# A change to a kernel

A Trainium2 kernel in Tile. Each change is traced through the code before it is run; then its result is given, and at the end why.

## The inputs

From the reference program:

~~~python
D_MODEL = 2048
BATCH = 1
SEQ = 512
DEPTH = 1
HEAD_DIM = 128
ATTN_WIDTH = D_MODEL // 2
ATTN_HEADS = ATTN_WIDTH // HEAD_DIM
POOL_WIDTH = D_MODEL // 2
POOL_WINDOWS = (2, 4, 8, 16)
POOL_GROUPS = len(POOL_WINDOWS)
POOL_GROUP_WIDTH = POOL_WIDTH // POOL_GROUPS
DILATED_PATTERNS = ((128, 1), (512, 4), (2048, 16))
SUB_BLOCK = 128
D_FF = 4 * D_MODEL
ROPE_THETA = 10000.0
LN_EPS = 1e-5
DEEPNORM_ALPHA = (2.0 * DEPTH) ** 0.25
DEEPNORM_BETA = (8.0 * DEPTH) ** -0.25
IN_SPLITS = (ATTN_WIDTH, 2 * ATTN_WIDTH, 3 * ATTN_WIDTH, 3 * ATTN_WIDTH + POOL_WIDTH,
             3 * ATTN_WIDTH + POOL_WIDTH + D_MODEL)
IN_WIDTH = 3 * ATTN_WIDTH + POOL_WIDTH + 2 * D_MODEL
kernel_name = "dilated_attn_pool_gated_hybrid_deepnorm"
_drawn_inputs = setup_inputs
def setup_inputs(seed: int = 0) -> dict:
    key = jax.random.key(seed)
    ks = jax.random.split(key, 20)
    f32 = jnp.float32
    def nrm(k, shape, fan_in, gain=1.0):
        return jax.random.normal(k, shape, f32) * (gain * fan_in ** -0.5)
    x = jax.random.normal(ks[0], (BATCH, SEQ, D_MODEL), f32)
    positions = (jnp.arange(SEQ, dtype=jnp.int32)[None, :]
                 + jax.random.randint(ks[1], (BATCH, 1), 0, 1024, dtype=jnp.int32))
    w_in = jnp.concatenate([
        nrm(ks[2], (DEPTH, D_MODEL, 2 * ATTN_WIDTH), D_MODEL),
        nrm(ks[3], (DEPTH, D_MODEL, ATTN_WIDTH), D_MODEL, DEEPNORM_BETA),
        nrm(ks[4], (DEPTH, D_MODEL, POOL_WIDTH), D_MODEL),
        nrm(ks[5], (DEPTH, D_MODEL, 2 * D_MODEL), D_MODEL),
    ], axis=-1)
    w_pool = nrm(ks[6], (DEPTH, POOL_GROUPS, POOL_GROUP_WIDTH, POOL_GROUP_WIDTH), POOL_GROUP_WIDTH)
    pool_scale = 1.0 + 0.1 * jax.random.normal(ks[7], (DEPTH, POOL_WIDTH), f32)
    w_branch_attn = nrm(ks[8], (DEPTH, ATTN_WIDTH, D_MODEL), ATTN_WIDTH, DEEPNORM_BETA)
    w_branch_pool = nrm(ks[9], (DEPTH, POOL_WIDTH, D_MODEL), POOL_WIDTH, DEEPNORM_BETA)
    w_out = nrm(ks[10], (DEPTH, D_MODEL, D_MODEL), D_MODEL, DEEPNORM_BETA)
    ln_mix_g = 1.0 + 0.05 * jax.random.normal(ks[11], (DEPTH, D_MODEL), f32)
    ln_mix_b = 0.02 * jax.random.normal(ks[12], (DEPTH, D_MODEL), f32)
    w_ff1 = nrm(ks[13], (DEPTH, D_MODEL, D_FF), D_MODEL, DEEPNORM_BETA)
    w_ff2 = nrm(ks[14], (DEPTH, D_FF, D_MODEL), D_FF, DEEPNORM_BETA)
    ln_ff_g = 1.0 + 0.05 * jax.random.normal(ks[15], (DEPTH, D_MODEL), f32)
    ln_ff_b = 0.02 * jax.random.normal(ks[16], (DEPTH, D_MODEL), f32)
    return {"x": x, "positions": positions, "w_in": w_in, "w_pool": w_pool,
            "pool_scale": pool_scale, "w_branch_attn": w_branch_attn,
            "w_branch_pool": w_branch_pool, "w_out": w_out, "ln_mix_g": ln_mix_g,
            "ln_mix_b": ln_mix_b, "w_ff1": w_ff1, "w_ff2": w_ff2,
            "ln_ff_g": ln_ff_g, "ln_ff_b": ln_ff_b}
def setup_inputs(seed=0):
    import zlib
    import numpy as np
    out = dict(_drawn_inputs(seed))
    spreads = {}
    factors = {'pool_scale': 4.09, 'w_branch_attn': 3.165, 'ln_mix_b': 2.89, 'ln_ff_b': 2.902}
    for name, (base, spread) in spreads.items():
        noise = np.random.default_rng([zlib.crc32(name.encode()), seed]).standard_normal(out[name].shape)
        drawn = base * np.exp(spread * noise) if base else spread * noise
        out[name] = __import__('jax').numpy.asarray(drawn.astype(out[name].dtype))
    for name, factor in factors.items():
        out[name] = (out[name] * factor).astype(out[name].dtype)
    return out
~~~

## The kernel

This version passes the check below.

~~~python
from contextlib import ExitStack
import numpy as np
import concourse.bass as bass
import concourse.tile as tile
from concourse import mybir
from concourse._compat import with_exitstack
F32 = mybir.dt.float32
F32R = mybir.dt.float32r
I32 = mybir.dt.int32
AF = mybir.ActivationFunctionType
OP = mybir.AluOpType
PSUM = bass.MemoryType.PSUM
P = 128
S = 512
DM = 2048
HD = 128
NH = 8
AW = 1024
PW = 1024
DFF = 8192
WINDOWS = (2, 4, 8, 16)
PATTERNS = ((128, 1), (512, 4), (2048, 16))
THETA = 10000.0
EPS = 1e-5
ALPHA = 2.0 ** 0.25
SCALE = HD ** -0.5
NEG = -3.0e38
TWO_PI = 2.0 * np.pi
KK = 2
C_MADD, C_CNT, C_ID, C_RC, C_IF, C_W = 0, 512, 1024, 1152, 1216, 1217
def shape_constants():
    c = np.zeros((P, C_W), np.float32)
    q = np.arange(P)[:, None]
    for blk in range(4):
        dist = P * (3 - blk) + q - np.arange(P)[None, :]
        cnt = np.zeros((P, P), np.float32)
        for window, dilation in PATTERNS:
            cnt += (dist >= 0) & (dist % dilation == 0) & (dist <= window)
        c[:, C_CNT + blk * P:C_CNT + (blk + 1) * P] = cnt
        c[:, C_MADD + blk * P:C_MADD + (blk + 1) * P] = np.where(cnt > 0, 0.0, NEG)
    c[:, C_ID:C_ID + P] = np.eye(P)
    for g, w in enumerate(WINDOWS):
        c[:, C_RC + 16 * g:C_RC + 16 * g + 16] = 1.0 / np.minimum(np.arange(1, 17), w)
    half = HD // 2
    f = np.float64(THETA) ** (-np.arange(half, dtype=np.float64) / half)
    c[:, C_IF] = np.concatenate([f, f])
    return c
class Group:
    def __init__(self, w, nk, mode, act, evac, toks=(0, 4), side=()):
        self.w, self.nk, self.mode, self.act, self.evac = w, nk, mode, act, evac
        self.toks, self.side = toks, list(side)
        self.before = None
        self.ps = None
        self.keep = None
@with_exitstack
def decoder_layer(ctx: ExitStack, tc: tile.TileContext, x, positions, w_in, w_pool, pool_scale,
                  w_branch_attn, w_branch_pool, w_out, ln_mix_g, ln_mix_b, w_ff1, w_ff2,
                  ln_ff_g, ln_ff_b, consts, vectors, out):
    nc = tc.nc
    G = ctx.enter_context(tc.tile_pool(name="G", bufs=1))
    PS = ctx.enter_context(tc.tile_pool(name="PS", bufs=1, space=PSUM))
    ctx.enter_context(tc.manual_schedule())
    cst = G.tile([P, C_W], F32, name="cst")
    vec = G.tile([P, 40], F32, name="vec")
    psc, gcol, bcol = vec[:, :8], vec[:, 8:24], vec[:, 24:40]
    nh = G.tile([P, 1], F32, name="nh")
    stats = G.tile([P, 4, 4, 6], F32, name="stats")
    mv = G.tile([P, 4, 4], F32, name="mv")
    ident = cst[:, C_ID:C_ID + P]
    def split(dst_h, dst_l, src):
        nc.scalar.activation(dst_h, src, AF.Copy)
        nc.vector.tensor_tensor(dst_l, src, dst_h.bitcast(F32), op=OP.subtract)
    def act_tiles():
        return ([G.tile([P, 4, S], F32R, name="aH", bufs=4) for _ in range(4)],
                [G.tile([P, 4, S], F32R, name="aL", bufs=4) for _ in range(4)])
    groups, steps = [], []
    def add(*a, **k):
        g = Group(*a, **k)
        groups.append(g)
        return g
    raw, hi, lo = {}, {}, {}
    def load(i):
        g, k0 = steps[i]
        raw[i] = G.tile([P, KK, 512], F32, name="wr", bufs=3)
        nc.sync.dma_start(raw[i], g.w[k0 * P:(k0 + KK) * P, :].rearrange("(k p) n -> p k n", p=P))
    def split_w(i):
        g, k0 = steps[i]
        if g.keep is not None:
            if k0 % 4 == 0:
                g.keep.append((G.tile([P, 4, 512], F32R, name="kH", tag="aH", bufs=4),
                               G.tile([P, 4, 512], F32R, name="kL", tag="aL", bufs=4)))
            hi[i], lo[i] = (w[:, k0 % 4:k0 % 4 + KK] for w in g.keep[-1])
        else:
            hi[i] = G.tile([P, KK, 512], F32R, name="wh", bufs=3)
            lo[i] = G.tile([P, KK, 512], F32R, name="wl", bufs=3)
        split(hi[i], lo[i], raw.pop(i))
    def mult(i, mid):
        g, k0 = steps[i]
        t0, t1 = g.toks
        wh, wl = hi.pop(i), lo.pop(i)
        nb = 4 if g.mode == "ws" else t1 - t0
        if k0 == 0 and (g.mode == "ts" or t0 == 0):
            g.ps = [PS.tile([P, 512], F32, name="mm", bufs=6) for _ in range(nb)]
        for b in range(nb):
            if b == nb // 2:
                mid()
            for k in range(KK):
                ah, al = g.act(k0 + k)
                first, last = k0 + k == 0, k0 + k == g.nk - 1
                if g.mode == "ws":
                    c = slice(b * P, (b + 1) * P)
                    t = slice(t0 * P, t1 * P)
                    o = g.ps[b][:, t]
                    pairs = ((wh[:, k, c], ah[:, t]), (wh[:, k, c], al[:, t]), (wl[:, k, c], ah[:, t]))
                else:
                    t = slice((t0 + b) * P, (t0 + b + 1) * P)
                    o = g.ps[b]
                    pairs = ((ah[:, t], wh[:, k, :]), (ah[:, t], wl[:, k, :]), (al[:, t], wh[:, k, :]))
                for j, (l, r) in enumerate(pairs):
                    nc.tensor.matmul(o, l, r, start=first and j == 0, stop=last and j == 2)
    pos = [0, 0, 0]
    def more():
        fill(pos[1] - 2)
    def fill(i):
        while pos[1] < min(i + 3, len(steps)):
            if pos[0] == pos[1]:
                load(pos[0])
                pos[0] += 1
            split_w(pos[1])
            pos[1] += 1
            while pos[0] < min(pos[1] + 3, len(steps)):
                load(pos[0])
                pos[0] += 1
    def emit(gs):
        for g in gs:
            n = g.nk // KK
            side = list(g.side)
            if g.before is not None:
                g.before()
            for s in range(n):
                i = pos[2]
                fill(i)
                take = -(-len(side) // (n - s))
                now, side = side[:take], side[take:]
                def mid():
                    for f in now:
                        (f[0] if isinstance(f, tuple) else f)()
                mult(i, mid)
                pos[2] += 1
                if s == n - 1:
                    for b, p in enumerate(g.ps):
                        g.evac(b, p)
                for f in now:
                    if isinstance(f, tuple):
                        f[1]()
    def cols(w, n0):
        return w[:, n0:n0 + 512]
    L1s = ExitStack()
    L1 = L1s.enter_context(tc.tile_pool(name="L1", bufs=1))
    xs = []
    for c in range(4):
        xs.append(L1.tile([P, 4, 512], F32, name="xs", tag=f"mg{c}"))
    xv = x.rearrange("(t p) d -> p t d", p=P)
    xH, xL = act_tiles()
    def x_load(c, q):
        nc.sync.dma_start(xs[c][:, :, q * 256:(q + 1) * 256], xv[:, :, c * 512 + q * 256:c * 512 + (q + 1) * 256])
    def x_t(k):
        p = PS.tile([P, S], F32, name="tp", bufs=1) if k % 2 else PS.tile([P, S], F32, name="sc", bufs=1)
        for t in range(4):
            nc.tensor.transpose(p[:, t * P:(t + 1) * P], xs[k // 4][:, t, (k % 4) * P:(k % 4 + 1) * P], ident)
        split(xH[k // 4][:, k % 4, :], xL[k // 4][:, k % 4, :], p)
    def xact(k):
        return xH[k // 4][:, k % 4, :], xL[k // 4][:, k % 4, :]
    ypH = [None] * 8
    ypL = [None] * 8
    mg = [None] * 4
    qT, kT, oH, oL = [None] * NH, [None] * NH, [None] * NH, [None] * NH
    vt = {}
    uu = {}
    def u_evac(n):
        def f(b, p):
            if b % 2 == 0:
                uu[2 * n + b // 2] = TA[0].tile([P, 2, S], F32, name="uu", bufs=2)
            nc.scalar.activation(uu[2 * n + b // 2][:, b % 2, :], p, AF.Copy)
        return f
    wp = {}
    def wpool_load():
        wp["r"] = L1.tile([P, 4, 2, 256], F32, name="wpr", tag="mg0")
        wp["h"] = L1.tile([P, 4, 2, 256], F32R, name="wph", tag="mg1")
        wp["l"] = L1.tile([P, 4, 2, 256], F32R, name="wpl", tag="mg2")
        for g in range(4):
            nc.sync.dma_start(wp["r"][:, g], w_pool[g].rearrange("(k p) d -> p k d", p=P))
    def wpool_split():
        split(wp["h"], wp["l"], wp["r"])
    pooled = {}
    def pool_sum(g):
        u = uu[g]
        s, m = u, 1
        while m < WINDOWS[g]:
            d = TA[0].tile([P, 2, S], F32, name="ss", bufs=2)
            nc.vector.tensor_copy(d[:, :, :m], s[:, :, :m])
            nc.vector.tensor_add(d[:, :, m:], s[:, :, m:], s[:, :, :S - m])
            s, m = d, 2 * m
        pooled[g] = s
    def pool_diff(g):
        s, u = pooled[g], uu.pop(g)
        d = s
        rc = cst[:, C_RC + 16 * g:C_RC + 16 * g + 16]
        for b in range(2):
            nc.vector.tensor_mul(d[:, b, :16], s[:, b, :16], rc)
        nc.vector.tensor_sub(d[:, :, :16], d[:, :, :16], u[:, :, :16])
        nc.vector.scalar_tensor_tensor(d[:, :, 16:], s[:, :, 16:], 1.0 / WINDOWS[g], u[:, :, 16:],
                                       op0=OP.mult, op1=OP.subtract)
        hl = L1.tile([P, 2, 2, S], F32R, name="phl", tag="mg3")
        split(hl[:, 0], hl[:, 1], d)
        pooled[g] = (hl[:, 0], hl[:, 1])
    def pool_map(g):
        h, l = pooled.pop(g)
        for b in range(2):
            p = PS.tile([P, S], F32, name="tp" if b else "sc", bufs=1)
            for k in range(2):
                c = slice(b * P, (b + 1) * P)
                for j, (a, r) in enumerate(((wp["h"], h), (wp["h"], l), (wp["l"], h))):
                    nc.tensor.matmul(p, a[:, g, k, c], r[:, k, :], start=k == 0 and j == 0,
                                     stop=k == 1 and j == 2)
            e = 2 * g + b
            ypH[e] = L1.tile([P, S], F32R, name="ypH", tag=f"q{e}")
            ypL[e] = L1.tile([P, S], F32R, name="ypL", tag=f"k{e}")
            nc.scalar.activation(ypH[e], p, AF.Copy, scale=psc[:, e:e + 1])
            nc.vector.scalar_tensor_tensor(ypL[e], p, psc[:, e:e + 1], ypH[e].bitcast(F32),
                                           op0=OP.mult, op1=OP.subtract)
    def yp_evac(n):
        def f(b, p):
            if b == 0:
                mg[n] = L1.tile([P, 4, S], F32, name="mg", tag=f"mg{n}")
            nc.scalar.activation(mg[n][:, b, :], p, AF.Copy)
        return f
    rope = {}
    def rope_tables():
        pi = TB[0].tile([P, S], I32, name="pi")
        nc.sync.dma_start(pi, bass.AP(tensor=positions.tensor, offset=positions.offset, ap=[[0, P], [1, S]]))
        ang = TB[0].tile([P, S], F32, name="ang")
        nc.vector.tensor_copy(ang, pi)
        nc.vector.tensor_scalar(ang, ang, cst[:, C_IF:C_IF + 1], None, op0=OP.mult)
        n = TB[0].tile([P, S], F32, name="n")
        magic = 12582912.0
        nc.vector.tensor_scalar(n, ang, 1.0 / TWO_PI, magic, op0=OP.mult, op1=OP.add)
        nc.vector.tensor_scalar(n, n, magic, None, op0=OP.subtract)
        c1 = 6.28125
        c2 = float(np.float32(np.floor((TWO_PI - c1) * 2.0 ** 21) / 2.0 ** 21))
        c3 = TWO_PI - c1 - c2
        for c in (c1, c2, c3):
            nc.vector.scalar_tensor_tensor(ang, n, -c, ang, op0=OP.mult, op1=OP.add)
        nc.vector.tensor_scalar(ang, ang, 3.1415925, -3.1415925, op0=OP.min, op1=OP.max)
        sn = TB[0].tile([P, S], F32, name="sn")
        cs = TB[0].tile([P, S], F32, name="cs")
        nc.scalar.activation(n, ang, AF.Abs)
        nc.scalar.activation(sn, ang, AF.Sin)
        hp = TB[0].tile([P, 1], F32, name="hp")
        nc.vector.memset(hp, float(np.pi / 2))
        nc.scalar.activation(cs, n, AF.Sin, bias=hp, scale=-1.0)
        nc.vector.tensor_scalar(sn[64:], sn[64:], -1.0, None, op0=OP.mult)
        rope["s"], rope["c"] = sn, cs
    def qk_evac(dst, n, letter):
        def f(b, p):
            h = 4 * n + b
            dst[h] = L1.tile([P, S], F32, name=letter + "T", tag=f"{letter}{h}")
            a = TB[0].tile([P, S], F32, name="ra", bufs=2)
            r = TB[0].tile([P, S], F32, name="rb", bufs=2)
            nc.vector.tensor_mul(r[:64], p[64:], rope["s"][64:])
            nc.vector.tensor_mul(r[64:], p[:64], rope["s"][:64])
            nc.vector.tensor_mul(a, p, rope["c"])
            nc.vector.tensor_add(dst[h], a, r)
        return f
    def v_evac(n):
        def f(b, p):
            if not vt:
                vt["v"] = L1.tile([P, 4, AW], F32, name="v")
            nc.scalar.activation(vt["v"][:, b, n * 512:(n + 1) * 512], p, AF.Copy)
        return f
    sm, pT, st = {}, {}, {}
    def s1a(i):
        h, qb = divmod(i, 4)
        n = (qb + 1) * P
        p = PS.tile([P, S], F32, name="sc", bufs=1)
        nc.tensor.matmul(p[:, :n], qT[h][:, qb * P:(qb + 1) * P], kT[h][:, :n], start=True, stop=True)
        sm[i] = TC[0].tile([P, S], F32, name="sm", bufs=4)
        st[i] = TC[0].tile([P, 4], F32, name="st", bufs=4)
        o = C_MADD + (3 - qb) * P
        nc.vector.tensor_add(sm[i][:, :n], p[:, :n], cst[:, o:o + n])
        nc.vector.reduce_max(st[i][:, 0:1], sm[i][:, :n], axis=mybir.AxisListType.X)
        nc.vector.tensor_scalar(st[i][:, 1:2], st[i][:, 0:1], -SCALE, None, op0=OP.mult)
        nc.scalar.activation(sm[i][:, :n], sm[i][:, :n], AF.Exp, bias=st[i][:, 1:2], scale=SCALE)
    def s1b(i):
        h, qb = divmod(i, 4)
        n = (qb + 1) * P
        o = C_CNT + (3 - qb) * P
        nc.vector.scalar_tensor_tensor(sm[i][:, :n], sm[i][:, :n], 1.0, cst[:, o:o + n], op0=OP.mult,
                                       op1=OP.mult, accum_out=st[i][:, 2:3])
        nc.vector.reciprocal(st[i][:, 3:4], st[i][:, 2:3])
        nc.scalar.activation(sm[i][:, :n], sm[i][:, :n], AF.Copy, scale=st[i][:, 3:4])
    def s2(i):
        h, qb = divmod(i, 4)
        if qb == 0:
            pT[h] = TC[0].tile([P, 4, S], F32, name="pT")
        p = PS.tile([P, S], F32, name="tp", bufs=1)
        for k in range(qb + 1):
            nc.tensor.transpose(p[:, k * P:(k + 1) * P], sm[i][:, k * P:(k + 1) * P], ident)
        nc.vector.tensor_copy(pT[h][:, :qb + 1, qb * P:(qb + 1) * P],
                              p[:, :(qb + 1) * P].rearrange("p (k q) -> p k q", q=P))
        sm.pop(i)
    def s3(h):
        p = PS.tile([P, S], F32, name="tp", bufs=1)
        for k in range(4):
            nc.tensor.matmul(p[:, k * P:], vt["v"][:, k, h * HD:(h + 1) * HD], pT[h][:, k, k * P:],
                             start=k == 0, stop=k == 3)
        oH[h] = L1.tile([P, S], F32R, name="oH", tag=f"q{h}")
        oL[h] = L1.tile([P, S], F32R, name="oL", tag=f"k{h}")
        split(oH[h], oL[h], p)
    def attention(s):
        def mid():
            if 0 <= s - 1 < 32:
                s1b(s - 1)
            if 0 <= s - 3 < 32:
                s2(s - 3)
            if s < 32:
                s1a(s)
        def end():
            if 0 <= s - 3 < 32 and (s - 3) % 4 == 3:
                s3((s - 3) // 4)
        return mid, end
    def gp_evac(n):
        def f(b, p):
            g = TC[0].tile([P, S], F32, name="sg", bufs=2)
            nc.scalar.activation(g, p, AF.Sigmoid)
            nc.vector.tensor_mul(mg[n][:, b, :], mg[n][:, b, :], g)
        return f
    sA = {}
    def ga_evac(n):
        def f(b, p):
            if b == 0:
                sA[n] = TC[0].tile([P, 4, S], F32, name="sA", tag="pT", bufs=1)
            nc.scalar.activation(sA[n][:, b, :], p, AF.Sigmoid)
        return f
    mH, mL = [None] * 4, [None] * 4
    def ba_evac(n):
        def f(b, p):
            nc.vector.tensor_mul(sA[n][:, b, :], sA[n][:, b, :], p)
            nc.vector.tensor_add(mg[n][:, b, :], mg[n][:, b, :], sA[n][:, b, :])
        return f
    def m_split(n):
        def f():
            mH[n] = G.tile([P, 4, S], F32R, name="aH", bufs=4)
            mL[n] = G.tile([P, 4, S], F32R, name="aL", bufs=4)
            for b in range(4):
                split(mH[n][:, b, :], mL[n][:, b, :], mg[n][:, b, :])
        return f
    L2 = {}
    yv = x.rearrange("(t p) d -> p t d", p=P)
    def o_evac(n, t0):
        def f(b, p):
            t = t0 + b
            a = L2["acc"][:, t, n * 512:(n + 1) * 512]
            nc.vector.scalar_tensor_tensor(a, a, ALPHA, p, op0=OP.mult, op1=OP.add)
            nc.vector.bn_stats(stats[:, t, n, :], a)
        return f
    def ln_stat(t):
        nc.vector.bn_aggr(mv[:, t, 0:2], stats[:, t])
        nc.vector.tensor_scalar(mv[:, t, 2:3], mv[:, t, 1:2], EPS, None, op0=OP.add)
        nc.gpsimd.tensor_tensor(mv[:, t, 3:4], mv[:, t, 2:3], nh, op=OP.pow)
    yH, yL = mH, mL
    def ln1_norm(t0):
        for t in (t0, t0 + 1):
            ln_stat(t)
        for t in (t0, t0 + 1):
            nc.vector.tensor_scalar(L2["acc"][:, t], L2["acc"][:, t], mv[:, t, 0:1], mv[:, t, 3:4],
                                    op0=OP.subtract, op1=OP.mult)
    def ln1_t(t0, j):
        p = PS.tile([P, 2, 2 * P], F32, name="sc" if j % 2 else "tp", bufs=1)
        y = L2["p"].tile([P, 2, 2 * P], F32, name="rl", bufs=2)
        for e in range(2):
            k = 2 * j + e
            for t in range(2):
                nc.tensor.transpose(p[:, e, t * P:(t + 1) * P], L2["acc"][:, t0 + t, k * P:(k + 1) * P], ident)
        for e in range(2):
            k = 2 * j + e
            nc.scalar.activation(y[:, e], p[:, e], AF.Identity, bias=bcol[:, k:k + 1], scale=gcol[:, k:k + 1])
        c = slice(2 * j % 4, 2 * j % 4 + 2)
        t = slice(t0 * P, (t0 + 2) * P)
        split(yH[j // 2][:, c, t], yL[j // 2][:, c, t], y)
    def ln1_side(t0):
        return [lambda: ln1_norm(t0)] + [lambda j=j: ln1_t(t0, j) for j in range(8)]
    def ln1_finish(t, op, v):
        a = L2["acc"][:, t]
        nc.vector.tensor_tensor(a, a, L2[v], op=op)
    def yact(k):
        return yH[k // 4][:, k % 4, :], yL[k // 4][:, k % 4, :]
    hH, hL = {}, {}
    def ff1_evac(n):
        def f(b, p):
            if b == 0:
                hH[n] = L2["p"].tile([P, 4, S], F32R, name="hH", bufs=4)
                hL[n] = L2["p"].tile([P, 4, S], F32R, name="hL", bufs=4)
            r = L2["p"].tile([P, S], F32, name="rl", bufs=2)
            nc.scalar.activation(r, p, AF.Relu)
            nc.scalar.activation(hH[n][:, b, :], r, AF.Square)
            nc.vector.tensor_mul(r, r, r)
            nc.vector.tensor_tensor(hL[n][:, b, :], r, hH[n][:, b, :].bitcast(F32), op=OP.subtract)
        return f
    def hact(c):
        return lambda k: (hH[2 * c + k // 4][:, k % 4, :], hL[2 * c + k // 4][:, k % 4, :])
    def ff2_evac(c, n, t0):
        def f(b, p):
            t = t0 + b
            a = L2["acc"][:, t, n * 512:(n + 1) * 512]
            if c == 0:
                nc.vector.scalar_tensor_tensor(a, a, ALPHA, p, op0=OP.mult, op1=OP.add)
            else:
                nc.vector.tensor_add(a, a, p)
            if c == 7:
                nc.vector.bn_stats(stats[:, t, n, :], a)
        return f
    ov = out.rearrange("(t p) d -> p t d", p=P)
    def ln_out(t):
        ln_stat(t)
        for n in range(2):
            c = slice(n * 1024, (n + 1) * 1024)
            a = L2["acc"][:, t, c]
            nc.vector.scalar_tensor_tensor(a, a, mv[:, t, 0:1], L2["g"][:, c], op0=OP.subtract, op1=OP.mult)
            nc.vector.scalar_tensor_tensor(a, a, mv[:, t, 3:4], L2["b"][:, c], op0=OP.mult, op1=OP.add)
            nc.sync.dma_start(ov[:, t, c], a)
    OFF = {"q": 0, "k": AW, "v": 2 * AW, "u": 3 * AW, "ga": 3 * AW + PW, "gp": 3 * AW + PW + DM}
    def win(name, n):
        return cols(w_in, OFF[name] + n * 512)
    U = [add(win("u", n), 16, "ws", xact, u_evac(n)) for n in range(2)]
    V = [add(win("v", n), 16, "ts", xact, v_evac(n)) for n in range(2)]
    Bp = [add(cols(w_branch_pool, n * 512), 8, "ws", lambda k: (ypH[k], ypL[k]), yp_evac(n)) for n in range(4)]
    Q = [add(win("q", n), 16, "ws", xact, qk_evac(qT, n, "q")) for n in range(2)]
    K = [add(win("k", n), 16, "ws", xact, qk_evac(kT, n, "k")) for n in range(2)]
    GP = [add(win("gp", n), 16, "ws", xact, gp_evac(n)) for n in range(4)]
    GB = []
    for n in range(4):
        GB.append(add(win("ga", n), 16, "ws", xact, ga_evac(n)))
        GB.append(add(cols(w_branch_attn, n * 512), 8, "ws", lambda k: (oH[k], oL[k]), ba_evac(n)))
    mact = lambda k: (mH[k // 4][:, k % 4, :], mL[k // 4][:, k % 4, :])
    O = [add(cols(w_out, n * 512), 16, "ts", mact, o_evac(n, 0)) for n in range(3)]
    O += [add(cols(w_out, 1536), 16, "ts", mact, o_evac(3, t0), toks=(t0, t0 + 2)) for t0 in (0, 2)]
    F = [add(cols(w_ff1, 0), 16, "ws", yact, lambda b, p: None, toks=(0, 2)),
         add(cols(w_ff1, 0), 16, "ws", yact, ff1_evac(0), toks=(2, 4))]
    FF = list(F)
    def ff1(n):
        FF.append(add(cols(w_ff1, n * 512), 16, "ws", yact, ff1_evac(n)))
    def ff2(c):
        w = w_ff2[c * 1024:(c + 1) * 1024, :]
        for n in range(4):
            FF.append(add(cols(w, n * 512), 8, "ts", hact(c), ff2_evac(c, n, 0)))
    for n in (1, 2, 3):
        ff1(n)
    for c in range(7):
        ff2(c)
        if c < 6:
            ff1(2 * c + 4)
            ff1(2 * c + 5)
    ff2(7)
    for g in groups:
        for k in range(0, g.nk, KK):
            steps.append((g, k))
    TA, TB, TC = [None], [None], [None]
    nc.scalar.dma_start(cst[:, C_ID:C_ID + P], consts[:, C_ID:C_ID + P])
    for c, q, w in ((0, 0, 0), (0, 1, 1), (1, 0, 2), (1, 1, None), (2, 0, None), (2, 1, None), (3, 0, None), (3, 1, None)):
        x_load(c, q)
        if w is not None:
            load(w)
    pos[0] = 3
    nc.scalar.dma_start(vec, vectors)
    nc.scalar.dma_start(cst[:, C_ID + P:], consts[:, C_ID + P:])
    nc.scalar.dma_start(cst[:, :C_ID], consts[:, :C_ID])
    nc.vector.memset(nh, -0.5)
    warm = L1.tile([P, 512], mybir.dt.bfloat16, name="warm", tag="q0")
    nc.vector.memset(warm, 0.0)
    p = PS.tile([P, 512], F32, name="mm", bufs=6)
    for i in range(8):
        nc.tensor.matmul(p, warm[:, :P], warm, start=True, stop=True)
    x_t(0)
    x_t(1)
    U[0].side = [lambda k=k: x_t(k) for k in range(2, 16)] + [wpool_load]
    with tc.tile_pool(name="TA", bufs=1) as TA[0]:
        U[1].side = [wpool_split]
        for g in range(4):
            (U[1], V[0])[g // 2].side += [lambda g=g: pool_sum(g), lambda g=g: pool_diff(g), lambda g=g: pool_map(g)]
        emit(U)
        emit(V)
        emit(Bp[:1])
    with tc.tile_pool(name="TB", bufs=1) as TB[0]:
        Bp[2].side = [rope_tables]
        emit(Bp[1:])
        emit(Q + K)
    with tc.tile_pool(name="TC", bufs=1) as TC[0]:
        at = [attention(s) for s in range(36)]
        for n in range(4):
            GP[n].side = at[8 * n:8 * n + 8]
        GB[0].side = at[32:]
        emit(GP)
        for n in range(4):
            if n == 3:
                GB[7].side = [m_split(0), m_split(1), m_split(2)]
            emit(GB[2 * n:2 * n + 2])
        m_split(3)()
    L1s.close()
    L2s = ctx.enter_context(ExitStack())
    L2["p"] = L2s.enter_context(tc.tile_pool(name="L2", bufs=1))
    L2["acc"] = L2["p"].tile([P, 4, DM], F32, name="acc")
    for t in range(4):
        nc.scalar.dma_start(L2["acc"][:, t], yv[:, t])
    L2["g"] = L2["p"].tile([P, DM], F32, name="hH", bufs=4)
    L2["b"] = L2["p"].tile([P, DM], F32, name="hL", bufs=4)
    def bcast(v):
        return bass.AP(tensor=v.tensor, offset=v.offset, ap=[[0, P], [1, DM]])
    nc.scalar.dma_start(L2["g"], bcast(ln_mix_g))
    nc.scalar.dma_start(L2["b"], bcast(ln_mix_b))
    l0, l2 = ln1_side(0), ln1_side(2)
    nop = lambda: None
    O[4].side = [l0[0], nop] + l0[1:7]
    F[0].side = [(l2[0], l0[7]), l0[8]] + l2[1:7]
    F[1].side = [l2[7], l2[8]] + [nop] * 6
    FF[2].side = [lambda t=t: ln1_finish(t, OP.mult, "g") for t in range(4)]
    FF[2].side += [lambda t=t: ln1_finish(t, OP.add, "b") for t in range(4)]
    emit(O)
    emit(F[:1])
    F[1].ps = F[0].ps
    emit(F[1:])
    def gb():
        L2["g"] = L2["p"].tile([P, DM], F32, name="g2", tag="hH", bufs=4)
        L2["b"] = L2["p"].tile([P, DM], F32, name="b2", tag="hL", bufs=4)
        nc.scalar.dma_start(L2["g"], bcast(ln_ff_g))
        nc.scalar.dma_start(L2["b"], bcast(ln_ff_b))
    FF[-4].side = [gb]
    for g in FF[-2:]:
        g.keep = []
    FF[-3].side = [(lambda: None, more)] * 4
    emit(FF[2:-2])
    for t in range(4):
        ts = slice(t * P, (t + 1) * P)
        for n in (2, 3):
            g = FF[n - 4]
            p = PS.tile([P, 512], F32, name="mm", bufs=6)
            for k in range(8):
                if t == 0 and k % KK == 0:
                    more()
                ah, al = g.act(k)
                wh, wl = (w[:, k % 4] for w in g.keep[k // 4])
                for j, (l, r) in enumerate(((ah, wh), (ah, wl), (al, wh))):
                    nc.tensor.matmul(p, l[:, ts], r, start=k + j == 0, stop=k == 7 and j == 2)
            ff2_evac(7, n, t)(0, p)
        ln_out(t)
_INS = ["x", "positions", "w_in", "w_pool", "pool_scale", "w_branch_attn", "w_branch_pool", "w_out",
        "ln_mix_g", "ln_mix_b", "w_ff1", "w_ff2", "ln_ff_g", "ln_ff_b"]
def kernel(**inputs):
    import concourse.bacc as bacc
    from concourse.bass_utils import run_bass_kernel_spmd
    nc = bacc.Bacc("TRN2", target_bir_lowering=False, num_devices=1)
    arrays, args = {}, []
    def give(name, a):
        a = np.ascontiguousarray(a)
        arrays[f"in_{name}"] = a
        args.append(nc.dram_tensor(f"in_{name}", a.shape, mybir.dt.from_np(a.dtype), kind="ExternalInput").ap())
    for name in _INS:
        give(name, np.asarray(inputs[name])[0])
    give("consts", shape_constants())
    give("vectors", np.concatenate([np.asarray(inputs[n])[0].reshape(-1, P).T
                                    for n in ("pool_scale", "ln_mix_g", "ln_mix_b")], axis=1))
    args.append(nc.dram_tensor("out_0", (S, DM), F32, kind="ExternalOutput").ap())
    with tile.TileContext(nc) as tc:
        decoder_layer(tc, *args)
    r = run_bass_kernel_spmd(nc, [arrays], core_ids=[0])
    return r.results[0]["out_0"].reshape(1, S, DM)
~~~

## The check

Each version is built for the chip and then run in the instruction-level simulator with its race detector on. The run must end, and the outputs must be finite and agree with the reference within bounds. A version can fail by a data race, a semaphore race, a deadlock, NaN or inf, wrong values, a read of memory that it has not written, or a refusal by the build. The simulator fills memory that was never written with NaN and refuses most reads of bytes that still belong to an earlier tile. Tile gives a tile its slot at its first write; tiles of one tag take their slots in the order in which the code first writes them, while other ready work may be reordered; a deadlock over slots is found when the kernel is built. The race detector takes semaphore waits and drains, with what follows from them, as order. Queue order serves between TensorE's matmuls and transposes, except in the row-tile case below; on another engine it does not order a compute instruction's write after an earlier compute instruction's read, whatever the distance. It also counts as data races, when nothing orders them, two engines on one PSUM bank and 32-partition quadrant, reads included; two matmuls from different row tiles of one tiling mode into one bank and quadrant; and two Pool instructions in which different Q7 cores both read or both write the same 16 partitions, the cores being counted from each operand's start partition. A wait on an engine's compute instruction covers its earlier compute instructions. Most reads of SBUF or PSUM bytes last written under another tensor's name are refused, padding included.

## Change 1, to the kernel above

~~~diff
--- before.py
+++ after.py
@@ -51,14 +51,15 @@
         self.toks, self.side = toks, list(side)
         self.before = None
         self.ps = None
-        self.keep = None
+        self.order = (0, 1, 2, 3)
 @with_exitstack
 def decoder_layer(ctx: ExitStack, tc: tile.TileContext, x, positions, w_in, w_pool, pool_scale,
                   w_branch_attn, w_branch_pool, w_out, ln_mix_g, ln_mix_b, w_ff1, w_ff2,
-                  ln_ff_g, ln_ff_b, consts, vectors, out):
+                  ln_ff_g, ln_ff_b, consts, vectors, out, h_parts, h_rest, y_parts):
     nc = tc.nc
     G = ctx.enter_context(tc.tile_pool(name="G", bufs=1))
-    PS = ctx.enter_context(tc.tile_pool(name="PS", bufs=1, space=PSUM))
+    PSs = ctx.enter_context(ExitStack())
+    PS = PSs.enter_context(tc.tile_pool(name="PS", bufs=1, space=PSUM))
     ctx.enter_context(tc.manual_schedule())
     cst = G.tile([P, C_W], F32, name="cst")
     vec = G.tile([P, 40], F32, name="vec")
@@ -80,19 +81,16 @@
         return g
     raw, hi, lo = {}, {}, {}
     def load(i):
+        if not isinstance(steps[i], tuple):
+            return steps[i].load()
         g, k0 = steps[i]
         raw[i] = G.tile([P, KK, 512], F32, name="wr", bufs=3)
         nc.sync.dma_start(raw[i], g.w[k0 * P:(k0 + KK) * P, :].rearrange("(k p) n -> p k n", p=P))
     def split_w(i):
-        g, k0 = steps[i]
-        if g.keep is not None:
-            if k0 % 4 == 0:
-                g.keep.append((G.tile([P, 4, 512], F32R, name="kH", tag="aH", bufs=4),
-                               G.tile([P, 4, 512], F32R, name="kL", tag="aL", bufs=4)))
-            hi[i], lo[i] = (w[:, k0 % 4:k0 % 4 + KK] for w in g.keep[-1])
-        else:
-            hi[i] = G.tile([P, KK, 512], F32R, name="wh", bufs=3)
-            lo[i] = G.tile([P, KK, 512], F32R, name="wl", bufs=3)
+        if not isinstance(steps[i], tuple):
+            return steps[i].split()
+        hi[i] = G.tile([P, KK, 512], F32R, name="wh", bufs=3)
+        lo[i] = G.tile([P, KK, 512], F32R, name="wl", bufs=3)
         split(hi[i], lo[i], raw.pop(i))
     def mult(i, mid):
         g, k0 = steps[i]
@@ -119,6 +117,7 @@
                 for j, (l, r) in enumerate(pairs):
                     nc.tensor.matmul(o, l, r, start=first and j == 0, stop=last and j == 2)
     pos = [0, 0, 0]
+    late = []
     def more():
         fill(pos[1] - 2)
     def fill(i):
@@ -143,13 +142,15 @@
                 take = -(-len(side) // (n - s))
                 now, side = side[:take], side[take:]
                 def mid():
+                    if late:
+                        late.pop(0)()
                     for f in now:
                         (f[0] if isinstance(f, tuple) else f)()
                 mult(i, mid)
                 pos[2] += 1
                 if s == n - 1:
-                    for b, p in enumerate(g.ps):
-                        g.evac(b, p)
+                    for b in g.order[:len(g.ps)]:
+                        g.evac(b, g.ps[b])
                 for f in now:
                     if isinstance(f, tuple):
                         f[1]()
@@ -356,11 +357,12 @@
                 split(mH[n][:, b, :], mL[n][:, b, :], mg[n][:, b, :])
         return f
     L2 = {}
+    acc = []
     yv = x.rearrange("(t p) d -> p t d", p=P)
     def o_evac(n, t0):
         def f(b, p):
             t = t0 + b
-            a = L2["acc"][:, t, n * 512:(n + 1) * 512]
+            a = acc[t][:, n * 512:(n + 1) * 512]
             nc.vector.scalar_tensor_tensor(a, a, ALPHA, p, op0=OP.mult, op1=OP.add)
             nc.vector.bn_stats(stats[:, t, n, :], a)
         return f
@@ -373,7 +375,7 @@
         for t in (t0, t0 + 1):
             ln_stat(t)
         for t in (t0, t0 + 1):
-            nc.vector.tensor_scalar(L2["acc"][:, t], L2["acc"][:, t], mv[:, t, 0:1], mv[:, t, 3:4],
+            nc.vector.tensor_scalar(acc[t], acc[t], mv[:, t, 0:1], mv[:, t, 3:4],
                                     op0=OP.subtract, op1=OP.mult)
     def ln1_t(t0, j):
         p = PS.tile([P, 2, 2 * P], F32, name="sc" if j % 2 else "tp", bufs=1)
@@ -381,7 +383,7 @@
         for e in range(2):
             k = 2 * j + e
             for t in range(2):
-                nc.tensor.transpose(p[:, e, t * P:(t + 1) * P], L2["acc"][:, t0 + t, k * P:(k + 1) * P], ident)
+                nc.tensor.transpose(p[:, e, t * P:(t + 1) * P], acc[t0 + t][:, k * P:(k + 1) * P], ident)
         for e in range(2):
             k = 2 * j + e
             nc.scalar.activation(y[:, e], p[:, e], AF.Identity, bias=bcol[:, k:k + 1], scale=gcol[:, k:k + 1])
@@ -391,43 +393,163 @@
     def ln1_side(t0):
         return [lambda: ln1_norm(t0)] + [lambda j=j: ln1_t(t0, j) for j in range(8)]
     def ln1_finish(t, op, v):
-        a = L2["acc"][:, t]
-        nc.vector.tensor_tensor(a, a, L2[v], op=op)
+        nc.vector.tensor_tensor(acc[t], acc[t], L2[v], op=op)
+    def y_save(t):
+        if t < 2:
+            for n in (1, 3):
+                c = slice(n * 512, (n + 1) * 512)
+                nc.vector.tensor_tensor(acc[t + 2][:, c], acc[t + 2][:, c], acc[t][:, c], op=OP.subtract)
+        nc.gpsimd.dma_start(y_parts[t], acc[t])
     def yact(k):
         return yH[k // 4][:, k % 4, :], yL[k // 4][:, k % 4, :]
-    hH, hL = {}, {}
-    def ff1_evac(n):
-        def f(b, p):
-            if b == 0:
-                hH[n] = L2["p"].tile([P, 4, S], F32R, name="hH", bufs=4)
-                hL[n] = L2["p"].tile([P, 4, S], F32R, name="hL", bufs=4)
+    def ff1_evac(g):
+        R = {}
+        def parts(j):
+            tags = ("h4", "h5", "h6") if j == 0 or g == 15 else ("h1", "h2", "h3")
+            r = R.pop(j)
+            for d, a, b, op in ((4, 0, 2, OP.add), (5, 4, 1, OP.subtract), (6, 1, 0, OP.subtract), (7, 3, 5, OP.subtract)):
+                nc.vector.tensor_tensor(r[:, d], r[:, a], r[:, b], op=op)
+            h = L2["p"].tile([P, 8, 256], F32R, name="hpH", tag=tags[1])
+            l = L2["p"].tile([P, 8, 256], F32R, name="hpL", tag=tags[2])
+            s = 0 if g >= 14 else 1
+            split(h[:, s:], l[:, s:], r[:, s:])
+            q = 2 * (g % 2) + j
+            for e, v in enumerate((h, l)):
+                nc.gpsimd.dma_start(h_parts[g // 2, e, :, :, q].rearrange("s p f -> p s f"), v[:, 1:].bitcast(F32))
+                if g >= 14:
+                    nc.gpsimd.dma_start(h_rest[e, :, q], v[:, 0].bitcast(F32))
+        def f(b, p):
+            j = b % 2
+            if b < 2:
+                R[j] = L2["p"].tile([P, 8, 256], F32, name="hpR", tag="h4" if j == 0 or g == 15 else "h1")
             r = L2["p"].tile([P, S], F32, name="rl", bufs=2)
             nc.scalar.activation(r, p, AF.Relu)
-            nc.scalar.activation(hH[n][:, b, :], r, AF.Square)
-            nc.vector.tensor_mul(r, r, r)
-            nc.vector.tensor_tensor(hL[n][:, b, :], r, hH[n][:, b, :].bitcast(F32), op=OP.subtract)
-        return f
-    def hact(c):
-        return lambda k: (hH[2 * c + k // 4][:, k % 4, :], hL[2 * c + k // 4][:, k % 4, :])
-    def ff2_evac(c, n, t0):
-        def f(b, p):
-            t = t0 + b
-            a = L2["acc"][:, t, n * 512:(n + 1) * 512]
-            if c == 0:
-                nc.vector.scalar_tensor_tensor(a, a, ALPHA, p, op0=OP.mult, op1=OP.add)
+            nc.scalar.activation(R[j][:, 2 * (b // 2):2 * (b // 2) + 2], r, AF.Square)
+            if b >= 2:
+                if g == 15:
+                    parts(j)
+                else:
+                    late.append(lambda: parts(j))
+        return f
+    MO = (("11", 1), ("21", 3), ("22", 7), ("11", 4), ("E", 6), ("22", 5), ("21", 2))
+    first_tags = {"11": "w0", "21": "w1", "22": "w2", "12": "w3", "E": "w4"}
+    hop, part, PS2 = {}, {}, [None]
+    seeded = {1: (2, 0), 2: (2, 512), 6: (0, 0), 3: (0, 512)}
+    def h_load(c, m):
+        v = L2["p"].tile([P, 2, 4, 256], F32R, name="hop", tag=f"h{m}")
+        for e in range(2):
+            nc.gpsimd.dma_start(v[:, e], h_parts[c, e, MO[m][1] - 1])
+        hop[m] = v
+    def w_rows(c, k):
+        return w_ff2[c * 1024:(c + 1) * 1024].rearrange("(a k b p) n -> k p a b n", a=2, k=2, b=2)[k]
+    class Unit:
+        def __init__(self, c, u):
+            self.c, self.u, self.b, self.tag, self.next = c, u, {}, {}, None
+        def get(self, role):
+            self.b[role] = L2["p"].tile([P, 4, 512], F32, name="w2", tag=self.tag[role])
+            if role != "E":
+                k, n = int(role[0]) - 1, int(role[1]) - 1
+                c0 = self.u * 1024 + n * 512
+                for a in range(2):
+                    nc.sync.dma_start(self.b[role][:, 2 * a:2 * a + 2], w_rows(self.c, k)[:, a, :, c0:c0 + 512])
+        def give(self, role, new):
+            if self.next is None:
+                spare.append(self.tag[role])
             else:
-                nc.vector.tensor_add(a, a, p)
-            if c == 7:
-                nc.vector.bn_stats(stats[:, t, n, :], a)
-        return f
+                self.next.tag[new] = self.tag[role]
+                if new != "E":
+                    self.next.get(new)
+    class Piece:
+        def __init__(self, unit, j):
+            self.u, self.j = unit, j
+        def load(self):
+            pass
+        def split(self):
+            u, j = self.u, self.j
+            b = u.b
+            m, half = divmod(j, 2)
+            self.h = G.tile([P, KK, 512], F32R, name="wh", bufs=3)
+            self.l = G.tile([P, KK, 512], F32R, name="wl", bufs=3)
+            split(self.h, self.l, b[MO[m][0]][:, 2 * half:2 * half + 2])
+            tt = nc.vector.tensor_tensor
+            if j == 3:
+                tt(b["11"], b["12"], b["11"], op=OP.subtract)
+            elif j == 5:
+                u.get("E")
+                tt(b["E"], b["22"], b["12"], op=OP.subtract)
+                u.give("12", "11")
+            elif j == 7:
+                tt(b["22"], b["22"], b["11"], op=OP.subtract)
+                u.give("11", "21")
+            elif j == 9:
+                tt(b["21"], b["21"], b["22"], op=OP.subtract)
+                u.give("E", "22")
+            elif j == 11:
+                u.give("22", "12")
+            elif j == 13:
+                u.give("21", "E")
+        def mult(self):
+            u, (m, half) = self.u, divmod(self.j, 2)
+            if half == 0:
+                u.ps = PS2[0].tile([P, 2, 512], F32, name="pp", bufs=4)
+            a = hop[m]
+            for t in range(2):
+                for k in range(KK):
+                    q = 2 * half + k
+                    s = slice(t * P, (t + 1) * P)
+                    ah, al = a[:, 0, q, s], a[:, 1, q, s]
+                    for j, (l, r) in enumerate(((ah, self.h[:, k]), (ah, self.l[:, k]), (al, self.h[:, k]))):
+                        nc.tensor.matmul(u.ps[:, t], l, r, start=q + j == 0, stop=q == 3 and j == 2)
+            if half:
+                p = part[u.u, m]
+                if u.c == 0 and m not in seeded:
+                    nc.scalar.activation(p, u.ps, AF.Copy)
+                else:
+                    nc.vector.tensor_tensor(p, p, u.ps, op=OP.add)
+                if u.u == 1:
+                    h_load(u.c + 1, m)
+                elif u.c == 7 and m in (2, 3, 4):
+                    tail_load(m)
+    spare, kept, rest = [], [], {}
+    def bcast(v):
+        return bass.AP(tensor=v.tensor, offset=v.offset, ap=[[0, P], [1, DM]])
+    def tail_load(m):
+        if m == 2:
+            rest["h"] = L2["p"].tile([P, 2, 4, 256], F32R, name="hop", tag="h2")
+            for e in range(2):
+                nc.gpsimd.dma_start(rest["h"][:, e], h_rest[e])
+        else:
+            rest[m] = L2["p"].tile([P, DM], F32, name="ln", tag=f"h{m}")
+            nc.gpsimd.dma_start(rest[m], bcast(ln_ff_g if m == 3 else ln_ff_b))
+    class Last:
+        def __init__(self, j):
+            self.j = j
+        def load(self):
+            n, k, a = self.j // 4, self.j // 2 % 2, self.j % 2
+            self.r = G.tile([P, KK, 512], F32, name="wr", bufs=3)
+            nc.sync.dma_start(self.r, w_rows(7, k)[:, a, :, (2 + n) * 512:(3 + n) * 512])
+        def split(self):
+            if self.j < 3:
+                h = G.tile([P, KK, 512], F32R, name="wh", bufs=3)
+                l = G.tile([P, KK, 512], F32R, name="wl", bufs=3)
+            else:
+                v = L2["p"].tile([P, 2, KK, 512], F32R, name="wk", tag=spare.pop(0))
+                h, l = v[:, 0], v[:, 1]
+            split(h, l, self.r)
+            kept.append((h, l))
+    def combine(u):
+        def f(m, a, b):
+            return lambda: nc.vector.tensor_tensor(part[u, m], part[u, a], part[u, b], op=OP.add)
+        return [f(5, 0, 5), f(4, 5, 4), f(2, 2, 5), f(2, 2, 3), f(6, 6, 4), f(3, 3, 4), f(1, 1, 0)]
+    def block(t, n):
+        return part[n // 2, (6, 3, 1, 2)[2 * (t // 2) + n % 2]][:, t % 2]
     ov = out.rearrange("(t p) d -> p t d", p=P)
     def ln_out(t):
         ln_stat(t)
-        for n in range(2):
-            c = slice(n * 1024, (n + 1) * 1024)
-            a = L2["acc"][:, t, c]
-            nc.vector.scalar_tensor_tensor(a, a, mv[:, t, 0:1], L2["g"][:, c], op0=OP.subtract, op1=OP.mult)
-            nc.vector.scalar_tensor_tensor(a, a, mv[:, t, 3:4], L2["b"][:, c], op0=OP.mult, op1=OP.add)
+        for n in range(4):
+            a, c = block(t, n), slice(n * 512, (n + 1) * 512)
+            nc.vector.scalar_tensor_tensor(a, a, mv[:, t, 0:1], rest[3][:, c], op0=OP.subtract, op1=OP.mult)
+            nc.vector.scalar_tensor_tensor(a, a, mv[:, t, 3:4], rest[4][:, c], op0=OP.mult, op1=OP.add)
             nc.sync.dma_start(ov[:, t, c], a)
     OFF = {"q": 0, "k": AW, "v": 2 * AW, "u": 3 * AW, "ga": 3 * AW + PW, "gp": 3 * AW + PW + DM}
     def win(name, n):
@@ -447,24 +569,18 @@
     O += [add(cols(w_out, 1536), 16, "ts", mact, o_evac(3, t0), toks=(t0, t0 + 2)) for t0 in (0, 2)]
     F = [add(cols(w_ff1, 0), 16, "ws", yact, lambda b, p: None, toks=(0, 2)),
          add(cols(w_ff1, 0), 16, "ws", yact, ff1_evac(0), toks=(2, 4))]
-    FF = list(F)
-    def ff1(n):
-        FF.append(add(cols(w_ff1, n * 512), 16, "ws", yact, ff1_evac(n)))
-    def ff2(c):
-        w = w_ff2[c * 1024:(c + 1) * 1024, :]
-        for n in range(4):
-            FF.append(add(cols(w, n * 512), 8, "ts", hact(c), ff2_evac(c, n, 0)))
-    for n in (1, 2, 3):
-        ff1(n)
-    for c in range(7):
-        ff2(c)
-        if c < 6:
-            ff1(2 * c + 4)
-            ff1(2 * c + 5)
-    ff2(7)
+    F += [add(cols(w_ff1, n * 512), 16, "ws", yact, ff1_evac(n)) for n in range(1, 16)]
+    for g in F:
+        g.order = (0, 2, 1, 3)
+    units = [Unit(c, u) for c in range(8) for u in range(2)][:-1]
+    for a, b in zip(units, units[1:]):
+        a.next = b
+    units[0].tag = dict(first_tags)
+    pieces = [Piece(u, j) for u in units for j in range(14)]
     for g in groups:
         for k in range(0, g.nk, KK):
             steps.append((g, k))
+    steps += pieces + [Last(j) for j in range(8)]
     TA, TB, TC = [None], [None], [None]
     nc.scalar.dma_start(cst[:, C_ID:C_ID + P], consts[:, C_ID:C_ID + P])
     for c, q, w in ((0, 0, 0), (0, 1, 1), (1, 0, 2), (1, 1, None), (2, 0, None), (2, 1, None), (3, 0, None), (3, 1, None)):
@@ -509,49 +625,73 @@
     L1s.close()
     L2s = ctx.enter_context(ExitStack())
     L2["p"] = L2s.enter_context(tc.tile_pool(name="L2", bufs=1))
-    L2["acc"] = L2["p"].tile([P, 4, DM], F32, name="acc")
     for t in range(4):
-        nc.scalar.dma_start(L2["acc"][:, t], yv[:, t])
-    L2["g"] = L2["p"].tile([P, DM], F32, name="hH", bufs=4)
-    L2["b"] = L2["p"].tile([P, DM], F32, name="hL", bufs=4)
-    def bcast(v):
-        return bass.AP(tensor=v.tensor, offset=v.offset, ap=[[0, P], [1, DM]])
-    nc.scalar.dma_start(L2["g"], bcast(ln_mix_g))
-    nc.scalar.dma_start(L2["b"], bcast(ln_mix_b))
+        acc.append(L2["p"].tile([P, DM], F32, name="acc", tag=f"w{t}"))
+        nc.scalar.dma_start(acc[t], yv[:, t])
+    L2["g"] = L2["p"].tile([P, DM], F32, name="ln", tag="h0")
+    L2["b"] = L2["p"].tile([P, DM], F32, name="ln", tag="w4")
+    for v, w in (("g", ln_mix_g), ("b", ln_mix_b)):
+        nc.scalar.dma_start(L2[v], bcast(w))
     l0, l2 = ln1_side(0), ln1_side(2)
     nop = lambda: None
     O[4].side = [l0[0], nop] + l0[1:7]
     F[0].side = [(l2[0], l0[7]), l0[8]] + l2[1:7]
     F[1].side = [l2[7], l2[8]] + [nop] * 6
-    FF[2].side = [lambda t=t: ln1_finish(t, OP.mult, "g") for t in range(4)]
-    FF[2].side += [lambda t=t: ln1_finish(t, OP.add, "b") for t in range(4)]
+    F[2].side = [lambda v=v: nc.scalar.activation(L2[v], L2[v], AF.Copy, scale=ALPHA) for v in "gb"]
+    for t in range(4):
+        F[2].side.append(lambda t=t: ln1_finish(t, OP.mult, "g"))
+        F[3].side.append(lambda t=t: ln1_finish(t, OP.add, "b"))
+    F[4].side = [lambda t=t: y_save(t) for t in range(4)]
+    F[15].side = [lambda r=r: units[0].get(r) for r in ("11", "21", "22", "12")] + [lambda: h_load(0, 0)]
+    F[16].side = [nop] * 4 + [lambda m=m: h_load(0, m) for m in (1, 2, 3)]
     emit(O)
     emit(F[:1])
     F[1].ps = F[0].ps
     emit(F[1:])
-    def gb():
-        L2["g"] = L2["p"].tile([P, DM], F32, name="g2", tag="hH", bufs=4)
-        L2["b"] = L2["p"].tile([P, DM], F32, name="b2", tag="hL", bufs=4)
-        nc.scalar.dma_start(L2["g"], bcast(ln_ff_g))
-        nc.scalar.dma_start(L2["b"], bcast(ln_ff_b))
-    FF[-4].side = [gb]
-    for g in FF[-2:]:
-        g.keep = []
-    FF[-3].side = [(lambda: None, more)] * 4
-    emit(FF[2:-2])
+    PSs.close()
+    PS2[0] = ctx.enter_context(tc.tile_pool(name="PS2", bufs=1, space=PSUM))
+    for m in (4, 5, 6):
+        h_load(0, m)
+    tiles = [G.tile([P, 4, 512], F32, name="part", tag="aH" if i < 4 else "aL", bufs=4) for i in range(7)]
+    for u in range(2):
+        for m in range(7):
+            i = 7 * u + m
+            part[u, m] = tiles[i // 2][:, 2 * (i % 2):2 * (i % 2) + 2]
+            if m in seeded:
+                t, c = seeded[m]
+                nc.sync.dma_start(part[u, m], y_parts[t:t + 2, :, u * 1024 + c:u * 1024 + c + 512].rearrange("t p c -> p t c"))
+    for p in pieces:
+        fill(pos[2])
+        if late:
+            late.pop(0)()
+        p.mult()
+        pos[2] += 1
+        if p.j == 13 and (p.u.c, p.u.u) == (6, 1):
+            late.extend(combine(1))
+    late.extend(combine(0))
+    for n in range(2):
+        for t in range(4):
+            late.append(lambda t=t, n=n: nc.vector.bn_stats(stats[:, t, n, :], block(t, n)))
     for t in range(4):
-        ts = slice(t * P, (t + 1) * P)
-        for n in (2, 3):
-            g = FF[n - 4]
-            p = PS.tile([P, 512], F32, name="mm", bufs=6)
-            for k in range(8):
-                if t == 0 and k % KK == 0:
-                    more()
-                ah, al = g.act(k)
-                wh, wl = (w[:, k % 4] for w in g.keep[k // 4])
-                for j, (l, r) in enumerate(((ah, wh), (ah, wl), (al, wh))):
-                    nc.tensor.matmul(p, l[:, ts], r, start=k + j == 0, stop=k == 7 and j == 2)
-            ff2_evac(7, n, t)(0, p)
+        ps = PS2[0].tile([P, 2, 512], F32, name="pp", bufs=4)
+        s = slice(t % 2 * P, (t % 2 + 1) * P)
+        for j in range(8):
+            if t == 0:
+                more()
+                for f in late[:2]:
+                    f()
+                del late[:2]
+            n, k, a = j // 4, j // 2 % 2, j % 2
+            op = (rest["h"], hop[6], hop[0], hop[1])[2 * (t // 2) + k]
+            h, l = kept[j]
+            for e in range(KK):
+                ah, al = op[:, 0, 2 * a + e, s], op[:, 1, 2 * a + e, s]
+                for i, (x0, w0) in enumerate(((ah, h[:, e]), (ah, l[:, e]), (al, h[:, e]))):
+                    nc.tensor.matmul(ps[:, n], x0, w0, start=j % 4 + e + i == 0, stop=j % 4 == 3 and e == 1 and i == 2)
+            if j % 4 == 3:
+                v = block(t, 2 + n)
+                nc.vector.tensor_tensor(v, v, ps[:, n], op=OP.add)
+                nc.vector.bn_stats(stats[:, t, 2 + n, :], v)
         ln_out(t)
 _INS = ["x", "positions", "w_in", "w_pool", "pool_scale", "w_branch_attn", "w_branch_pool", "w_out",
         "ln_mix_g", "ln_mix_b", "w_ff1", "w_ff2", "ln_ff_g", "ln_ff_b"]
@@ -570,6 +710,9 @@
     give("vectors", np.concatenate([np.asarray(inputs[n])[0].reshape(-1, P).T
                                     for n in ("pool_scale", "ln_mix_g", "ln_mix_b")], axis=1))
     args.append(nc.dram_tensor("out_0", (S, DM), F32, kind="ExternalOutput").ap())
+    args.append(nc.dram_tensor("h_parts", (8, 2, 7, P, 4, 256), F32, kind="Internal").ap())
+    args.append(nc.dram_tensor("h_rest", (2, P, 4, 256), F32, kind="Internal").ap())
+    args.append(nc.dram_tensor("y_parts", (4, P, DM), F32, kind="Internal").ap())
     with tile.TileContext(nc) as tc:
         decoder_layer(tc, *args)
     r = run_bass_kernel_spmd(nc, [arrays], core_ids=[0])
~~~

### Trace

1. Hunks in order.
- `Group.keep` becomes `order`.
- Three DRAM arguments are added: `h_parts`, `h_rest`, `y_parts`.
- `PS` moves into a closable stack.
- `load` and `split_w` dispatch to objects.
- `late` is popped in `mid`.
- The accumulator becomes four tiles under tags w0..w3, and `y_save` spills it to DRAM.
- `ff1_evac` builds eight slots per feature pair under tags h1..h6.
- `Unit`, `Piece`, `Last`, `combine` and `block` replace FF2 with a seven-product scheme.
- `PS2` (tag pp, 4 × 2 banks) replaces `PS`. The `part` tiles use tags aH and aL.

2. Space. Tags w0..w4 and h0..h6 are each 8 KiB: [P,2048], [P,8,256], [P,2,4,256] and [P,2,2,512] are all 8192 bytes. With rl that is 12·8192 + 2·2048 = 102400 bytes. The old L2 was acc 32768 + hH 32768 + hL 32768 + rl 4096 = 102400, which is equal. G keeps its tags, and `part` is 8 KiB in the aH and aL slots. PSUM is 6+1+1 banks, then after `PSs.close()` 4·2 = 8. Both fit.

3. Is the algebra right? `f` writes feature block b into slots 2(b//2) and the next, one per token half. So slots 0..3 are A11, A21, A12, A22. Then r4 = A11+A12, r5 = r4−A21, r6 = A21−A11, r7 = A22−r5. This is Winograd with the token halves exchanged, so slot 0 is not an operand. `MO` gives A21·B11, A22·B21, r7·B22, r4·T1, r6·T3, r5·T2 and A12·(B21−T2).

`combine` runs p5=p0+p5, p4=p5+p4, p2=p2+p5+p3, p6=p6+p4, p3=p3+p4, p1=p1+p0. The reversed sign of the last product matches the plus in p6. `block` maps (6,3) to tokens 0–255 and (1,2) to tokens 256–511. The signs agree.

4. K order. Slot index q = 2(g%2)+j. `w_rows` splits 1024 rows as (a k b p), with a the group parity, k the block half and b = j. Index 2a+b is the same q.

5. Weight edits. Product m uses pieces 2m and 2m+1.
- At j=3, "11" becomes T1, after pieces 0 and 1 were split.
- At j=5, E = B22−B12, after piece 5's split.
- At j=7, "22" becomes T2, before pieces 10 and 11.
- At j=9, "21" becomes B21−T2, before pieces 12 and 13.

Each `give` follows the last read of its role. The next unit's "11", "21", "22", "12" and E get tags at j=5, 7, 9, 11, 13, and E is first written at its own j=5. Unit 14 appends five spare tags, and `Last` j=3..7 pops five. The counts meet.

6. Residual. `L2[g]` and `L2[b]` are scaled by ALPHA, then the eight `ln1_finish` calls run, four in F[2] and four in F[3]. `y_save(0)` and `y_save(1)` subtract acc[t] from acc[t+2] in column blocks 1 and 3 before acc[2] and acc[3] are saved. Block 2 of `part` is seeded with y2−y0 and receives p3, which is seeded with y0, so it ends at y2. Blocks 1, 6 and 3 are seeded directly. Products 0, 4 and 5 are first written by the Copy at c=0. Every part has a writer before its first add.

7. Tags h1..h6 through FF1. Order is b = 0, 2, 1, 3. For g=0, R[0] takes h4 and R[1] takes h1, and the two `parts` run in the next group's first two mids. For g=14 they run in F[16] steps 0 and 1, and `h_load(0,1)` comes at step 4 after four nops. For g=15 both parts use h4..h6 and run at once; R[1] takes h4 only after parts(0) has read R[0]. Products 4..6 are loaded after `emit(F)`. No tag's new write precedes an old reader in program order.

8. Slot 0 of hpH and hpL is unwritten for g<14. The DMA takes `v[:, 1:]`, and slot 0 is stored only when g >= 14, where `s` is 0. No unwritten byte is read.

9. DRAM order: could `h_load` overtake the spill? The Trainium skill's DMA page says the same queue or engine does not order one DMA after another; a completion wait does. Reuse of h5/h6 and h2/h3 waits for the storing DMAs, and later Pool DMAs wait on data produced after that. Products 5 and 6's first loads take h5 and h6, so g=15's stores from each of these tags are complete before the load into that tag issues. Loads at h2 and h3 wait for g=14's second pair. `y_parts` is read from the sync queue, behind `units[0].get` on w0..w3, which must wait for the `y_save` reads of acc. A completion wait therefore stands between each store and its load, even without tracking of the raw DRAM tensors.

10. Run-ahead. During F[16] steps 6 and 7, `fill` splits pieces 0 and 1, which need only "11", fetched in F[15] step 0. After the last piece, `fill` has split Last 0 and 1. At t=0 `more` adds one per j for j=0..5, so kept[j] exists each time. Last 0..2 take wh/wl slots whose pieces were already multiplied. `late` holds 7+8 = 15 calls, and 8·2 = 16 are drained at t=0 before `ln_out(0)`. combine(1), seven calls, drains within the 14 pieces of unit (7,0).

11. Operands at the tail. Tokens half 0 use `rest["h"]` (A11) and hop[6] (A12); half 1 uses hop[0] and hop[1]. `tail_load` replaces h2, h3 and h4 only after their products, and `h_load` is not called for c=7. `rest[3]` and `rest[4]` are gain and bias.

12. Legality. `h_load` moves F32 into F32R. The Trainium skill's DMA page says a float32r destination always casts and that casts are Pool only; it is `nc.gpsimd`, so it is allowed. Matmul outputs are one bank each. Adds take one PSUM input. Start and stop per bank: q+j==0 opens, q==3 with j==2 closes. At the tail VectorE reads bank n=0 while TensorE writes bank n=1, which are different banks.

13. One shape question: `nc.scalar.activation(R[j][:, 2 * (b // 2):2 * (b // 2) + 2], r, AF.Square)` has output [P,2,256] and input [P,512]. The element counts agree at 512 in the same order. No printed line shows the builder's shape test, and the Trainium skill does not say. This stays a small refusal risk.

14. Closing `PS` while L2 is open concerns a different memory, and all its tiles are finished by then. The `PS2` tiles follow its releases.

15. Weighing: no certain fault appears. The riskiest new access is the `y_parts` and `h_parts` round trip, closed by tag reuse such as `units[0].get` on w0..w3. What remains is the unequal shapes in step 13. The forecast is that the version passes.

Verdict before the run: it passes the check (chance of passing: 76 in 100).

### Result

The version passed the check.

## Why change 1 passed

A near version deadlocked:

~~~text
DeadlockException: Deadlock detected!
Tile wr_11873 (needed by I-11874, InstDMACopy from kernel.py::88) is waiting for a slot of tag 'wr' (without tag= or offset=, a tile's tag is its name) of pool 'G' (bufs=3); all of that tag's slots are held by wr_11763, wr_11796, wr_11829.
Tile hpR_11862 (needed by I-11865, InstActivation from kernel.py::427) is waiting for a slot of tag 'h1' of pool 'L2' (bufs=1); all of that tag's slots are held by hop_11744.
If the tiles on a line above must be live at the same time, raise bufs= for their tag or give some of them another tag.
  line 716, in kernel: with tile.TileContext(nc) as tc:
~~~

From that version to this one:

~~~diff
--- before.py
+++ after.py
@@ -643,6 +643,6 @@
         F[3].side.append(lambda t=t: ln1_finish(t, OP.add, "b"))
     F[4].side = [lambda t=t: y_save(t) for t in range(4)]
-    F[14].side = [lambda r=r: units[0].get(r) for r in ("11", "21", "22", "12")] + [lambda: h_load(0, 0)]
-    F[15].side = [nop] * 4 + [lambda m=m: h_load(0, m) for m in (1, 2, 3)]
+    F[15].side = [lambda r=r: units[0].get(r) for r in ("11", "21", "22", "12")] + [lambda: h_load(0, 0)]
+    F[16].side = [nop] * 4 + [lambda m=m: h_load(0, m) for m in (1, 2, 3)]
     emit(O)
     emit(F[:1])
~~~

The riskiest point is the tag shared by FF1 scratch and the product operands. `F[0]` and `F[1]` are both feature group 0, so `F[15]` is g=14 and `F[16]` is g=15.

For g=14, `ff1_evac` takes `R[1]` from `h1`, and its `parts` then take `h2` and `h3`. For g=15, every such tile uses `h4` to `h6`. A `hop` tile in `h1` is released only after product 1's matmuls, which are written after all of FF1. So `h_load(0, 1)` must come after g=14's first write of `R[1]`, and the loads into `h2` and `h3` after its `parts`. Those run in `F[16]`'s first two mids, while the four `nop`s on `F[16].side` put the load at step 4.

The near version hung the same list on `F[15]`. The load was written at its step 4, before g=14's evacuation at its end. The message shows this: `hpR_11862` waits for `h1`, held by `hop_11744`. The `wr` line is likely secondary, with the splits that would free those slots queued behind the blocked activation `I-11865`.

The rule: tiles of one tag take slots in first-write order, as the setting says, and a `bufs=1` slot frees only after its tile's last use. Tile found the cycle while building, so nothing reached a chip.

The trace in hindsight. Step 7 decided it: it placed g=14's `parts` in `F[16]` steps 0 and 1 and `h_load(0,1)` at step 4, the very margin that the near version lost.

False as worded in step 11: "`h_load` is not called for c=7". `h_load(u.c + 1, m)` calls it with 7 from unit (6, 1); what holds is that the c=7 pieces make no call.

Step 13 left the builder's shape test open; the pass settles that the build accepts `[P,2,256]` from `[P,512]`.

To carry over. When prefetches share `bufs=1` tags with an earlier phase's scratch, find the last group that still first-writes each tag, counting list index against group number and deferred calls, and check that the prefetch is written after it.
